# A change to a kernel

A Trainium2 kernel in Tile. Each change is traced through the code before it is run; then its result is given, and at the end why.

## The inputs

From the reference program:

~~~python
D_MODEL = 2048
BATCH = 1
SEQ = 1024
DEPTH = 1
GRID_W = 64
CTX_LEN = 256
N_MIXERS = 2
N_HEADS = 16
HEAD_DIM = D_MODEL // N_HEADS
NA_MAX_ROWS = 8
NA_COLS = 16
CONV_WIDTH = 3
N_EXPERTS = 16
EC_FACTOR = 2
D_FF_EXPERT = D_MODEL // 2
N_MOD = 6
RMS_EPS = 1e-6
NEG_INF = -1e30
N_CONV_LAYERS = (DEPTH + N_MIXERS - 1) // N_MIXERS
N_NA_LAYERS = DEPTH // N_MIXERS
kernel_name = "hybrid_shortconv_natten_ecmoe_dit"
_drawn_inputs = setup_inputs
def setup_inputs(seed: int = 0) -> dict:
    key = jax.random.key(seed)
    ks = jax.random.split(key, 20)
    D, F, E = D_MODEL, D_FF_EXPERT, N_EXPERTS
    nrm = jax.random.normal
    return {
        'x': nrm(ks[0], (BATCH, SEQ, D), jnp.float32),
        'c': nrm(ks[1], (BATCH, D), jnp.float32),
        'ctx': nrm(ks[2], (BATCH, CTX_LEN, D), jnp.float32),
        'c_ctx': nrm(ks[3], (D,), jnp.float32),
        'w_ada': nrm(ks[4], (DEPTH, D, N_MOD * D), jnp.float32) * (0.5 * D ** -0.5),
        'b_ada': nrm(ks[5], (DEPTH, N_MOD * D), jnp.float32) * 0.01,
        'norm_g': 1.0 + 0.02 * nrm(ks[6], (DEPTH, 2, D), jnp.float32),
        'conv_w_in': nrm(ks[7], (N_CONV_LAYERS, D, 3 * D), jnp.float32) * D ** -0.5,
        'conv_w': nrm(ks[8], (N_CONV_LAYERS, CONV_WIDTH, D), jnp.float32) * CONV_WIDTH ** -0.5,
        'conv_w_out': nrm(ks[9], (N_CONV_LAYERS, D, D), jnp.float32) * D ** -0.5,
        'attn_w_qkv': nrm(ks[10], (N_NA_LAYERS, D, 3 * D), jnp.float32) * D ** -0.5,
        'attn_w_out': nrm(ks[11], (N_NA_LAYERS, D, D), jnp.float32) * D ** -0.5,
        'attn_rpb': 0.1 * nrm(ks[12], (N_NA_LAYERS, N_HEADS, 2 * NA_MAX_ROWS - 1, 2 * NA_COLS - 1), jnp.float32),
        'w_router': nrm(ks[13], (DEPTH, D, E), jnp.float32) * D ** -0.5,
        'w1': nrm(ks[14], (DEPTH, E, D, F), jnp.float32) * D ** -0.5,
        'w3': nrm(ks[15], (DEPTH, E, D, F), jnp.float32) * D ** -0.5,
        'w2': nrm(ks[16], (DEPTH, E, F, D), jnp.float32) * F ** -0.5,
        'final_g': 1.0 + 0.02 * nrm(ks[17], (D,), jnp.float32),
    }
def setup_inputs(seed=0):
    import zlib
    import numpy as np
    out = dict(_drawn_inputs(seed))
    spreads = {}
    factors = {'b_ada': 3.645, 'norm_g': 3.933, 'final_g': 2.823}
    for name, (base, spread) in spreads.items():
        noise = np.random.default_rng([zlib.crc32(name.encode()), seed]).standard_normal(out[name].shape)
        drawn = base * np.exp(spread * noise) if base else spread * noise
        out[name] = __import__('jax').numpy.asarray(drawn.astype(out[name].dtype))
    for name, factor in factors.items():
        out[name] = (out[name] * factor).astype(out[name].dtype)
    return out
~~~

## The kernel

This version passes the check below. Parts that the changes do not touch are left out, as marked.

~~~python
from contextlib import ExitStack
import concourse.bass as bass
import concourse.tile as tile
from concourse import mybir
from concourse._compat import with_exitstack
F32 = mybir.dt.float32
F32R = mybir.dt.float32r
BF16 = mybir.dt.bfloat16
I32 = mybir.dt.int32
AF = mybir.ActivationFunctionType
OP = mybir.AluOpType
AX = mybir.AxisListType
P = 128
N = 1024
D = 2048
E = 16
F = 1024
CAP = 128
NC_ = N // P
# ... lines 20 to 26 stand in the diff
@with_exitstack
def hybrid_layer(ctx: ExitStack, tc: tile.TileContext, x, c, w_ada, b_ada, norm_g, w_in, w_conv, w_out,
                 w_router, w1, w3, w2, final_g, out):
    nc = tc.nc
    x = x.rearrange("b n d -> (b n) d")
    out = out.rearrange("b n d -> (b n) d")
    consts = ctx.enter_context(tc.tile_pool(name="consts", bufs=1))
    slots = ctx.enter_context(tc.tile_pool(name="slots", bufs=4))
    scratch = ctx.enter_context(tc.tile_pool(name="scratch", bufs=1, space=bass.MemoryType.DRAM))
    psum = ctx.enter_context(tc.tile_pool(name="psum", bufs=2, space=bass.MemoryType.PSUM))
    ctx.enter_context(tc.manual_schedule())
    def slot(dtype=F32, name="s", tag="s"):
# ... lines 39 to 46 stand in the diff
        return psum.tile([P, 512], F32, name="tr", tag="tr", bufs=2)
    mm = nc.tensor.matmul
    def v3(t, b=128):
        return t.rearrange("p (a b) -> p a b", b=b)
    def split(raw, hi=None, lo=None):
        hi = part("hi") if hi is None else hi
        lo = part("lo") if lo is None else lo
        nc.scalar.copy(hi, raw)
        nc.vector.tensor_sub(lo, raw, hi.bitcast(F32))
        return hi, lo
    def rsqrt(y, v):
        nc.gpsimd.tensor_tensor(y, v, mhalf.to_broadcast([P, v.shape[1]]), op=OP.pow)
# ... lines 59 to 61 left out
    nc.vector.tensor_scalar(ident, iot, 0.0, None, op0=OP.is_equal)
    before = consts.tile([P, P], BF16, name="before")
    nc.vector.tensor_scalar(before, iot, 0.0, None, op0=OP.is_gt)
# ... lines 65 to 75 left out
    wp = work.enter_context(tc.tile_pool(name="work", bufs=2))
    rows = slot(name="rows", tag="w")[:, :P]
    nc.scalar.dma_start(rows[0:16], dram(c, 0, [P, 16], [1, P]))
    nc.scalar.dma_start(rows[16:48], dram(norm_g, 0, [P, 32], [1, P]))
    nc.scalar.dma_start(rows[48:96], dram(w_conv, 0, [P, 48], [1, P]))
    nc.scalar.dma_start(rows[96:128], dram(b_ada, 0, [P, 32], [1, P]))
    wr = consts.tile([P, KD, E], F32, name="wr")
    nc.scalar.dma_start(wr, dram(w_router, 0, [E, P], [P * E, KD], [1, E]))
    cols = consts.tile([P, P], F32, name="cols")
    silu_c = consts.tile([P, KD], F32, name="silu_c")
# ... lines 86 to 88 left out
    def wc(i, j):
        return cols[:, 48 + 16 * i + j:49 + 16 * i + j]
    rows2 = slot(name="rows2", tag="w")[:16, :P]
    nc.scalar.dma_start(rows2, dram(final_g, 0, [P, 16], [1, P]))
    fgc = consts.tile([P, KD], F32, name="fgc")
    def columns():
# ... lines 95 to 97 left out
        nc.scalar.activation(silu_c, cols[:, 0:16], AF.Silu)
        nc.vector.tensor_scalar(cols[:, 112:128], cols[:, 112:128], 1.0, None, op0=OP.add)
# ... lines 100 to 103 left out
    def spread(dst, col, b):
        ps = tr_bank()
        for i in range(4):
            nc.tensor.transpose(ps[:, i * P:(i + 1) * P], col[:, 4 * b + i:4 * b + i + 1].to_broadcast([P, P]), ident)
        nc.scalar.copy(dst, ps)
    G1 = consts.tile([P, KD], F32, name="G1")
    S1 = consts.tile([P, KD], F32, name="S1")
    G2 = consts.tile([P, KD], F32, name="G2")
    S2 = consts.tile([P, KD], F32, name="S2")
# ... lines 113 to 119 stand in the diff
                                  dram(w_ada, (2 * r + a) * P * 6 * D + g * 256, [6 * D, P], [D, 2], [1, 256]))
        else:
# ... lines 122 to 152 stand in the diff
        m, q = divmod(g, 4)
        if m == 2:
            ps = tr_bank()
            mm(ps[0:1], ones, acc, start=True, stop=True)
            row = acc[0:1]
            nc.scalar.copy(row, ps[0:1])
            nc.gpsimd.dma_start(mods[:, q * 512:(q + 1) * 512], row)
            return
        first = g not in wa_ps
        ps = wa_ps.pop(g, None)
        if first:
            ps = tr_bank()
        for b in range(4):
            mm(ps[:, b:b + 1], acc[:, b * P:(b + 1) * P], ones, start=first and b == 0, stop=True,
               skip_group_check=True)
        if g < 8:
            d2 = slice(2 * g, 2 * g + 2)
            nc.vector.tensor_add(S1[:, d2], ps[:, 0:2], ba1[:, d2])
            nc.vector.tensor_add(G1[:, d2], ps[:, 2:4], ba2[:, d2])
            nc.vector.tensor_mul(G1[:, d2], G1[:, d2], ng1[:, d2])
            return
        s = slice(4 * q, 4 * q + 4)
        if m == 4:
            nc.vector.scalar_tensor_tensor(G2[:, s], ps[:, :4], 1.0, ng2[:, s], op0=OP.add, op1=OP.mult)
# ... lines 177 to 196 stand in the diff
        for hf in range(2):
            nc.sync.dma_start(xrow[c_][hf], x[c_ * P:(c_ + 1) * P, hf * 1024:(hf + 1) * 1024])
    LA1 = 8
    for i in range(LA1):
        wa_load(i, "s")
    ss = consts.tile([P, NC_, 4], F32, name="ss")
    xT = {}
    xs = scratch.tile([8, P, N], F32, name="xs")
    def x_stats(c_):
        for hf in range(2):
            sq = slot(name="sq", tag="w")
            nc.scalar.activation(sq, xrow[c_][hf], AF.Square, accum_out=ss[:, c_, hf:hf + 1])
        v = ss[:, c_, 2:3]
        nc.vector.tensor_add(v, ss[:, c_, 0:1], ss[:, c_, 1:2])
        nc.vector.tensor_scalar(v, v, 1.0 / D, EPS, op0=OP.mult, op1=OP.add)
        rsqrt(ss[:, c_, 3:4], v)
    def x_scale(c_):
        for hf in range(2):
            nc.vector.tensor_scalar(xrow[c_][hf], xrow[c_][hf], ss[:, c_, 3:4], None, op0=OP.mult)
    def x_transpose(c_):
        for q in range(4):
            ps = acc_bank()
            for i in range(4):
# ... lines 220 to 226 stand in the diff
            else:
                nc.vector.tensor_copy(t, v3(ps))
            if c_ % 2 and q > 1:
                nc.gpsimd.dma_start(xs[4 * q - 8:4 * q - 4, :, (c_ - 1) * P:(c_ + 1) * P].rearrange("k p t -> p k t"),
                                    v3(xT.pop((q, c_ // 2)), 256))
        xrow[c_] = None
# ... lines 233 to 236 left out
    for c_ in range(NC_):
        if c_ + 2 < NC_:
            x_stats(c_ + 2)
        if c_ + 1 < NC_:
            x_scale(c_ + 1)
        x_transpose(c_)
    S = {}
    def cols_of(j):
        return S1[:, j:j + 1], G1[:, j:j + 1]
    def h_start(j):
        out_ = []
        for k in (2 * j, 2 * j + 1):
            b, g = cols_of(k)
            t = slot(name="hT", tag="s" if j < 2 else "c")
            for i in range(4):
                nc.scalar.activation(t[:, i * 256:(i + 1) * 256], v3(xT[k // 4, i], 256)[:, k % 4], AF.Identity,
                                     bias=b, scale=g)
            out_.append(t)
        if j % 2:
# ... lines 256 to 273 stand in the diff
        L, H = slice(0, 512), slice(512, 1024)
        raw, tl = {}, {}
        def two(name):
            tl[name] = slot(F32R, "sh"), slot(F32R, "sl")
            return tl[name]
        def a11():
            t = slot(F32R, "sa")
            nc.scalar.copy(t[:, L], ev[:, L])
            nc.vector.tensor_sub(t[:, H], ev[:, L], t[:, L].bitcast(F32))
            S[1, q] = t[:, L], t[:, H]
        def half(name, src, i, keys):
            if i == 0:
                two(name)
            hi, lo = tl[name]
            s = H if i else L
            nc.scalar.copy(hi[:, s], src[:, s])
            nc.vector.tensor_sub(lo[:, s], src[:, s], hi[:, s].bitcast(F32))
            S[keys[i], q] = hi[:, s], lo[:, s]
        def s12(i):
            if i == 0:
                raw[0] = slot(name="sr", tag=tag)
                nc.vector.tensor_add(raw[0][:, L], ev[:, H], od[:, H])
            else:
                nc.vector.tensor_sub(raw[0][:, H], raw[0][:, L], ev[:, L])
            half("12", raw[0], i, (5, 6))
        def s34(i):
            if i == 0:
                raw[1] = slot(name="sr", tag=tag)
                nc.vector.tensor_sub(raw[1][:, L], ev[:, L], ev[:, H])
            else:
                nc.vector.tensor_sub(raw[1][:, H], od[:, L], raw[0][:, H])
            half("34", raw[1], i, (7, 3))
# ... lines 306 to 355 stand in the diff
            sh, sl = S[p, q]
            c = slice(q * P, (q + 1) * P)
            for i, (w, a) in enumerate(((wh, sh), (wh, sl), (wl, sh))):
                mm(bank, w[:, c], a, start=start and q == qs[0] and i == 0, stop=q == qs[-1] and i == 2,
                   skip_group_check=True)
        if qs[-1] == NQ - 1:
            parts.pop((u, p))
# ... lines 363 to 403 stand in the diff
            bk = banks[b]
# ... lines 405 to 423 stand in the diff
            if q == 0:
                wide_bank[p] = tr_bank() if p == ORDER[-1] else acc_bank()
            product(u, p, wide_bank[p], (q,), q == 0)
    def wide_done(u):
        L, H = slice(0, 512), slice(512, 1024)
        c1, c2 = out_tiles(u)
        bk = wide_bank
        nc.scalar.copy(c1[:, L], bk[1])
        nc.vector.tensor_add(c2[:, L], bk[6], c1[:, L])
        nc.vector.tensor_add(c1[:, H], bk[7], c2[:, L])
        nc.vector.tensor_add(c1[:, L], bk[2], c1[:, L])
        nc.vector.tensor_add(c2[:, H], bk[5], c1[:, H])
        nc.vector.tensor_add(c2[:, L], bk[5], c2[:, L])
# ... lines 437 to 443 stand in the diff
        if g:
            wa_sum(g - 1)
            todo_s = s_steps(g - 1, h_start(g - 1), "s" if g < 3 else "c")
        for r in range(8):
            if g < 4:
                wa_step(8 * g + r, ON_PE)
                if 8 * g + r + LA1 < 32:
                    wa_load(8 * g + r + LA1, "s")
            if g == 0 and r == 4:
                w_load(0)
            if g == 1 and r == 4:
                w_load(1)
            if g == 1 and r > 0:
                produce(0, r - 1)
            if r > 1 - (g == 4) and todo_s:
                todo_s.pop(0)()
        while todo_s:
# ... lines 461 to 510 stand in the diff
    wo_n = [0, 0]
    def wo_load():
        i = wo_n[0]
        if i >= len(wo_seq):
            return
        pt, q, kp = wo_seq[i]
        t = slot(name="woraw", tag="s" if i < 4 else "a")
        nc.sync.dma_start(v3(t, 512), dram(w_out, 2 * kp * P * D + q * 512, [D, P], [P * D, 2], [1, 512]))
        wraw[i] = t
        wo_n[0] += 1
    def wo_split():
# ... lines 522 to 524 left out
        wo[wo_seq[i]] = split(wraw.pop(i))
# ... lines 526 to 528 left out
    def z_load(pt, i):
        c0, n = PARTS[pt]
        t = slot(name="zraw")[:, :zk(pt) * n * P]
        nc.sync.dma_start(v3(t, n * P), zd[i * zk(pt):(i + 1) * zk(pt), :, c0 * P:(c0 + n) * P]
                          .rearrange("k p t -> p k t"))
        zraw[pt, i] = t
    def z_split(pt, i):
        raw = zraw.pop((pt, i))
        w = zk(pt) * PARTS[pt][1] * P
        if pt == 0 and i == 0:
            hi, lo = own("xg", F32R, "hi"), own("xg", F32R, "lo")
        else:
            hi, lo = slot(F32R, "hi"), slot(F32R, "lo")
        zhl[pt, i] = split(raw, hi[:, :w], lo[:, :w])
    def x_load(pt, q):
        c0, n = PARTS[pt]
        xq_t[pt, q] = []
        for i in range(0, n, 2):
            m = min(2, n - i)
            t = slot(name="xq")[:, :m * 512]
            nc.sync.dma_start(v3(t, 512), dram(x, (c0 + i) * P * D + q * 512, [D, P], [P * D, m], [1, 512]))
# ... lines 550 to 552 left out
        pre.append((lambda kp=kp: z_load(0, kp)))
# ... lines 554 to 556 left out
            pre.append(wo_load)
        if kp in (4, 5):
            pre.append(wo_split)
    pre.append(lambda: z_split(0, 6))
    pre.append(lambda: x_load(0, 0))
    def pre_hook(n):
# ... lines 563 to 574 stand in the diff
    work.close()
    mp = ctx.enter_context(tc.tile_pool(name="moe", bufs=2))
    p2 = ctx.enter_context(ExitStack())
    wrp = consts.tile([P, KD, E], F32, name="wrp")
    nc.vector.tensor_tensor(wrp, wr, G2[:, :, None].to_broadcast([P, KD, E]), op=OP.mult)
    rbias = consts.tile([P, E], F32, name="rbias")
    rbias_row = consts.tile([1, E], F32, name="rbias_row")
    ps = tr_bank()
    for k in range(KD):
        mm(ps[:1, :E], S2[:, k:k + 1], wr[:, k], start=k == 0, stop=k == KD - 1)
    nc.vector.tensor_copy(rbias_row, ps[:1, :E])
    def spread_bias():
        ps = tr_bank()
        mm(ps[:, :E], ones_row, rbias_row, start=True, stop=True)
        nc.vector.tensor_copy(rbias, ps[:, :E])
    g1b = [own("y", name="g1b") for _ in range(2)]
    for i in range(2):
        nc.gpsimd.dma_start(g1b[i], mods[:, i * 1024:(i + 1) * 1024].to_broadcast([P, 1024]))
    x1d = [scratch.tile([N, 1024], F32, name=f"x1d{i}") for i in range(2)]
    accd = [scratch.tile([N, 1024], F32, name=f"accd{i}") for i in range(2)]
    def out_mm(bank, pt, i, q, k):
# ... lines 596 to 598 left out
        zs = slice((k % kz) * n * P + i * P, (k % kz) * n * P + (i + 1) * P)
        ws = slice((k % 2) * 512, (k % 2 + 1) * 512)
        mm(bank, zh[:, zs], wh[:, ws], start=k == 0, stop=False)
        mm(bank, zh[:, zs], wl[:, ws], start=False, stop=False)
        mm(bank, zl[:, zs], wh[:, ws], start=False, stop=k == KD - 1)
# ... lines 604 to 610 left out
        pt = 0 if ch < 3 else 1 if ch < 6 else 2
        return pt, ch - PARTS[pt][0]
    def xblock(ch, q):
        pt, i = part_of(ch)
        return xq_t[pt, q][i // 2][:, (i % 2) * 512:(i % 2 + 1) * 512]
    def out_evac(bank, ch, q):
        t = slot(name="tmp", tag="c")[:, :512]
# ... lines 618 to 620 left out
    def out_square(ch, q):
        t = slot(name="tmp", tag="c")[:, :512]
        nc.scalar.activation(t, xblock(ch, q), AF.Square, accum_out=ss2[:, ch, q:q + 1])
    def x1_store(pt, q):
        c0, n = PARTS[pt]
        for dst in (x1d, accd):
            for i in range(0, n, 2):
                m = min(2, n - i)
                r0 = (c0 + i) * P
                nc.gpsimd.dma_start(dst[q // 2][r0:r0 + m * P, (q % 2) * 512:(q % 2 + 1) * 512]
                                    .rearrange("(c p) d -> p c d", p=P),
                                    v3(xq_t[pt, q][i // 2], 512))
    def out_transpose(ch, q):
# ... lines 634 to 637 left out
        xT = slot(name="x1T", tag="w")[:, :512]
        nc.scalar.copy(xT, ps)
        return xT
    def out_logits(ch, q, xT):
        pt, i0 = part_of(ch)
        if pt not in lbank:
            lbank[pt] = acc_bank()
        for i in range(4):
            k = 4 * q + i
            mm(lbank[pt][:, i0 * E:(i0 + 1) * E], xT[:, i * P:(i + 1) * P], wrp[:, k],
               start=i0 == 0 and k == 0, stop=k == KD - 1, skip_group_check=True)
    log_todo = []
    def router_step():
        if log_todo:
            out_logits(*log_todo.pop(0))
        if todo:
            t = todo.pop(0)
            log_todo.append((*t, out_transpose(*t)))
    warm = consts.tile([P, 1], F32, name="warm")
    def rms2(pt):
        c0, n = PARTS[pt]
        v = sm[:, 0, :n]
        nc.vector.tensor_reduce(v, ss2[:, c0:c0 + n], axis=AX.X, op=OP.add)
        nc.vector.tensor_scalar(v, v, 1.0 / D, EPS, op0=OP.mult, op1=OP.add)
        rsqrt(r2[:, c0:c0 + n], v)
        nc.scalar.activation(warm, ones, AF.Exp)
    def softmax(pt):
        c0, n = PARTS[pt]
        r = r2[:, c0:c0 + n, None].to_broadcast([P, n, E])
        l3 = lg[:, :n]
        a = aff[:, c0:c0 + n]
        m, d = sm[:, 2, :n], sm[:, 3, :n]
        nc.vector.tensor_mul(l3, lbank[pt][:, :n * E].rearrange("p (c e) -> p c e", e=E), r)
        nc.vector.tensor_add(l3, l3, rbias[:, None, :].to_broadcast([P, n, E]))
        nc.vector.tensor_reduce(m, l3, axis=AX.X, op=OP.max)
        nc.vector.tensor_sub(l3, l3, m[:, :, None].to_broadcast([P, n, E]))
        nc.scalar.activation(l3, l3, AF.Exp)
        nc.vector.tensor_reduce(d, l3, axis=AX.X, op=OP.add)
        nc.vector.reciprocal(d, d)
        nc.vector.tensor_mul(a, l3, d[:, :, None].to_broadcast([P, n, E]))
# ... lines 678 to 698 left out
        while key not in wo:
            wo_load()
            wo_split()
    todo = []
    h2 = {}
    def out_part(pt, hooks):
        c0, n = PARTS[pt]
        kz = zk(pt)
        for q in range(4):
# ... lines 708 to 751 left out
            else:
                for i in range(n):
                    out_evac(bk[i], c0 + i, q)
                    out_square(c0 + i, q)
                    todo.append((c0 + i, q))
            x1_store(pt, q)
    chunks = []
    def up_chunks(e):
        for k in range(KD):
            for w in (w1, w3):
# ... lines 762 to 779 left out
    def c_load(tag="s"):
# ... lines 781 to 783 left out
        src, off, stride, _ = chunks[i]
        t = slot(name="craw", tag=tag)
        nc.sync.dma_start(t, dram(src, off, [stride, P], [1, 1024]))
        craw[i] = t
        nload[0] += 1
    def c_split():
# ... lines 790 to 792 left out
        if not is_nat(i):
            chl[i] = split(craw.pop(i))
        nsplit[0] += 1
    rows_e, rank_ps, rank_n = {}, {}, {}
    def rank_rows(e, c0, c1):
        if c0 == 0:
            rows_e[e] = slot(name="arow")
        for b in range(c0 // 4, (c1 + 3) // 4):
            lo, hi = max(c0, 4 * b), min(c1, 4 * b + 4)
            ps = tr_bank()
            for ch in range(lo, hi):
                nc.tensor.transpose(ps[:, (ch - 4 * b) * P:(ch - 4 * b + 1) * P],
                                    aff[:, ch, e:e + 1].to_broadcast([P, P]), ident)
            nc.scalar.copy(rows_e[e][:, lo * P:hi * P], ps[:, (lo - 4 * b) * P:(hi - 4 * b) * P])
    def rank_part(e, src, t0, t1):
# ... lines 808 to 811 left out
        a = aff[:, src, e:e + 1]
        g = slots.tile([P, 2048], BF16, name="cmp", tag="s", bufs=TAGS["s"])
        m = min(max(src + 1, t0), t1)
        if m > t0:
            nc.vector.tensor_scalar(g[:, t0 * P:m * P], row[:, t0 * P:m * P], a, None, op0=OP.is_lt)
        if t1 > m:
            nc.vector.tensor_scalar(g[:, m * P:t1 * P], row[:, m * P:t1 * P], a, None, op0=OP.is_le)
        own = t0 <= src < t1
        if own:
            nc.vector.scalar_tensor_tensor(g[:, N:N + P], row[:, src * P:(src + 1) * P], a, before,
                                           op0=OP.is_equal, op1=OP.mult)
        todo_mm = [(t, g[:, t * P:(t + 1) * P]) for t in range(t0, t1)]
        if own:
            todo_mm.append((src, g[:, N:N + P]))
        def count():
            for t, w in todo_mm:
                mm(ps[:, t:t + 1], w, ones_b[:, :1], start=rank_n[e] == 0, stop=True, skip_group_check=True)
# ... lines 829 to 831 left out
    def rank_flush():
        while rank_todo:
            rank_todo.pop(0)()
# ... lines 835 to 837 left out
    def prefetch(n, limit):
        for _ in range(n):
            if nload[0] < limit:
                c_load()
    hooks = {(0, 5): [spread_bias]}
    for q in range(4):
        for k in range(1, 16, 2):
            hooks.setdefault((q, k), []).append(lambda: wa_next(192, 2))
    out_part(0, hooks)
    hooks = {(0, 1): [lambda: rms2(0)], (0, 12): [lambda: softmax(0)]}
    for q in range(3):
        hooks.setdefault((q, 13), []).append(lambda: prefetch(2, K0))
    for i, f in enumerate(top_rounds(0)):
        hooks.setdefault((1 + i // 8, 2 * (i % 8)), []).append(f)
    out_part(1, hooks)
    hooks = {(0, 1): [lambda: rms2(1)], (0, 12): [lambda: softmax(1)], (1, 0): [lambda: rank_rows(0, 0, 6)]}
    for c_ in range(6):
        hooks.setdefault((1, 2 * c_ + 2), []).append(lambda c_=c_: rank_part(0, c_, 0, 6))
        hooks.setdefault((1, 2 * c_ + 4), []).insert(0, rank_flush)
    for i, f in enumerate(top_rounds(1)):
        hooks.setdefault((2 + i // 9, 1 + i % 9), []).append(f)
    for q in range(4):
        for k in range(1, 16, 2):
            hooks.setdefault((q, k), []).append(lambda q=q, k=k: prefetch(1 if k % 4 == 3 else q // 3,
# ... lines 862 to 867 left out
    def aux_put(i, v):
        nc.gpsimd.tensor_copy(aux[:, :, :, i], v)
        nc.gpsimd.tensor_tensor(aux[:, :, :, i + 1], v, aux[:, :, :, i].bitcast(F32), op=OP.subtract)
    out_part(2, hooks)
    rms2(2)
    while log_todo:
        out_logits(*log_todo.pop(0))
    softmax(2)
    aux_put(3, r2[:, :, None].to_broadcast([P, NC_, E]))
    aux_put(1, aff)
    while nload[0] < K1 + K2:
# ... lines 879 to 884 left out
    def place_1():
# ... lines 886 to 889 left out
        nc.vector.tensor_tensor(ge[:, 0], aff, tb, op=OP.is_gt)
        nc.vector.tensor_tensor(ge[:, 1], aff, tb, op=OP.is_equal)
    def place_2():
        pt = tr_bank()
        for k in range(NC_):
            mm(pt[:, :E], ones_b, ge[:, 0, k], start=k == 0, stop=k == NC_ - 1)
        nc.vector.tensor_scalar(need, pt[:, :E], -1.0, float(CAP), op0=OP.mult, op1=OP.add)
        pf = tr_bank()
        pf4 = pf[:, :2 * NC_ * E].rearrange("p (m c e) -> p m c e", m=2, c=NC_)
        for m in range(2):
            mm(pf4[:, m], before, ge[:, m], start=True, stop=False)
            for t in range(1, NC_):
                mm(pf4[:, m, t:], ones_b, ge[:, m, :NC_ - t], start=False, stop=t == NC_ - 1)
        nb = need[:, None, :].to_broadcast([P, NC_, E])
        nc.vector.tensor_tensor(sel, pf4[:, 1], nb, op=OP.is_lt)
        nc.vector.tensor_mul(sel, sel, ge[:, 1])
        nc.vector.tensor_add(sel, sel, ge[:, 0])
        nc.vector.tensor_tensor(pos_all, pf4[:, 1], nb, op=OP.min)
        nc.vector.tensor_add(pos_all, pf4[:, 0], pos_all)
        nc.vector.scalar_tensor_tensor(pos_all, pos_all, 1.0, sel, op0=OP.add, op1=OP.mult)
        nc.vector.tensor_scalar(pos_all, pos_all, -1.0, None, op0=OP.add)
    info, xg, oh_t = {}, {}, {}
    def select(e):
        if e == 0:
            pos = rank_ps.pop(e)[:, :NC_]
        else:
            pos = pos_all[:, :, e]
        oh = slot(F32R, "oh", "w")
        oh_t[e] = oh
        ps = tr_bank()
        for b in range(2):
            nc.vector.tensor_tensor(v3(oh)[:, 4 * b:4 * b + 4], slot_ids[:, None, :].to_broadcast([P, 4, P]),
                                    pos[:, 4 * b:4 * b + 4, None].to_broadcast([P, 4, P]), op=OP.is_equal)
            for k in range(4 * b, 4 * b + 4):
                mm(ps[:, :6], oh[:, k * P:(k + 1) * P], aux[:, k, e], start=k == 0, stop=k == NC_ - 1)
# ... lines 925 to 932 left out
    def gather(e):
        idx = info[e][1]
        xg[e] = [half_rows("xg") for _ in range(2)]
# ... lines 936 to 938 left out
    def gathered(e, hf):
        g = xg[e][hf]
        if e:
            nc.scalar.activation(g, g, AF.Copy, scale=info[e][0][:, 3:4])
# ... lines 943 to 945 left out
    def xe_part(e, b, quick=False):
# ... lines 947 to 950 left out
        t, hi, lo = xe[e][b // 2]
# ... lines 952 to 969 left out
        for i in range(4):
            k = 4 * b + i
            s = slice((k % 8) * P, (k % 8 + 1) * P)
            nc.scalar.activation(t[:, s], ps[:, i * P:(i + 1) * P], AF.Identity, bias=S2[:, k:k + 1],
                                 scale=G2[:, k:k + 1])
# ... lines 975 to 994 left out
    def hid_part(e, b):
        if b == 0:
            hT2[e] = (slot(F32R, "hh"), slot(F32R, "hl"))
        hh, hl = hT2[e]
# ... lines 999 to 1013 left out
        for _ in range(2):
# ... lines 1015 to 1029 left out
    def seg_down(e, hooks, emit):
        hh, hl = hT2[e]
# ... lines 1032 to 1046 left out
    def down_scatter(e, hooks):
        def emit(hf, yb):
            y = y_evac(e, hf, yb)
            nc.gpsimd.indirect_dma_start(out=accd[hf][:, :],
                                         out_offset=bass.IndirectOffsetOnAxis(ap=info[e][1][:, :1], axis=0),
                                         in_=y, in_offset=None, compute_op=OP.add)
        seg_down(e, hooks, emit)
    rank_rows(0, 6, 8)
    for c_ in (6, 7, 0, 1, 2, 3, 4, 5):
# ... lines 1056 to 1061 left out
    for _ in range(SL):
        c_split()
    for _ in range(NR0):
        rounds.pop(0)()
    for _ in range(2):
# ... lines 1067 to 1103 left out
    L = E - 1
# ... lines 1105 to 1213 left out
        args.append(nc.dram_tensor(name, a.shape, mybir.dt.from_np(a.dtype), kind="ExternalInput").ap())
# ... lines 1215 to 1219 left out
~~~

## The check

Each version is built for the chip and then run in the instruction-level simulator with its race detector on. The run must end, and the outputs must be finite and agree with the reference within bounds. A version can fail by a data race, a semaphore race, a deadlock, NaN or inf, wrong values, a read of memory that it has not written, or a refusal by the build. The simulator fills memory that was never written with NaN and refuses most reads of bytes that still belong to an earlier tile. Tile gives a tile its slot at its first write; tiles of one tag take their slots in the order in which the code first writes them, while other ready work may be reordered; a deadlock over slots is found when the kernel is built.

## Change 1, to the kernel above

~~~diff
--- before.py
+++ after.py
@@ -20,7 +20,7 @@
 KD = D // P
 KF = F // P
 EPS = 1e-6
-TAGS = {"s": 28, "p": 9, "w": 4, "c": 4, "a": 3}
+TAGS = {"s": 28, "p": 7, "w": 4, "c": 4, "a": 5}
 NQ = 4
 def dram(t, offset, *dims):
     return bass.AP(tensor=t.tensor, offset=t.offset + offset, ap=[list(d) for d in dims])
@@ -39,8 +39,12 @@
         return slots.tile([P, 1024], dtype, name=name, tag=tag, bufs=TAGS[tag])
     def own(tag, dtype=F32, name=None):
         return slot(dtype, name or tag, {"y": "c", "xg": "w"}[tag])
+    part_n = [None]
     def part(name):
-        return slot(F32R, name, "p")
+        if part_n[0] is None:
+            return slot(F32R, name, "p")
+        part_n[0] = (part_n[0] + 1) % 9
+        return slot(F32R, name, "p" if part_n[0] < 7 else "a")
     def acc_bank():
         return psum.tile([P, 512], F32, name="acc", tag="acc", bufs=6)
     def tr_bank():
@@ -113,7 +117,7 @@
     wa_raw = {}
     def wa_load(i, tag):
         g, r = divmod(i, 8)
-        t = slot(name="wa", tag=tag)
+        t = slot(name="wa", tag=tag) if isinstance(tag, str) else tag
         if g < 8:
             for a in range(2):
                 nc.sync.dma_start(t[:, a * 512:(a + 1) * 512].rearrange("p (m b) -> p m b", m=2),
@@ -122,31 +126,35 @@
             m, q = divmod(g, 4)
             col = m * D + q * 512
             if r == 0:
-                a = wp.tile([P, 512], F32, name="ada_acc") if g < 20 else slot(name="ada_acc", tag="w")[:, :512]
+                a = wp.tile([P, 512], F32, name="ada_acc") if g < 20 else slot(name="ada_acc")[:, :512]
                 nc.gpsimd.memset(a, 0.0)
                 nc.gpsimd.dma_start(a[0:1], dram(b_ada, col, [512, 1], [1, 512]))
                 wa_acc[g] = a
             nc.sync.dma_start(v3(t, 512), dram(w_ada, r * 2 * P * 6 * D + col, [6 * D, P], [P * 6 * D, 2], [1, 512]))
         wa_raw[i] = t
     wa_acc, wa_ps = {}, {}
-    def wa_step(i, on_pe=()):
+    def wa_part(i, a, on_pe=()):
         g, r = divmod(i, 8)
-        if r == 0 and g < 8:
+        if r == 0 and a == 0 and g < 8:
             wa_acc[g] = wp.tile([P, 512], F32, name="ada_acc")
             if on_pe:
                 wa_ps[g] = tr_bank()
         acc = wa_acc[g]
-        t = v3(wa_raw.pop(i), 512)
-        for a in range(2):
-            k = 2 * r + a
-            if k in on_pe:
-                for b in range(4):
-                    mm(wa_ps[g][:, b:b + 1], t[:, a, b * P:(b + 1) * P], silu_c[:, k:k + 1],
-                       start=k == on_pe[0] and b == 0, stop=False, skip_group_check=True)
-            elif k == 0 and g < 8:
-                nc.vector.tensor_scalar(acc, t[:, a], silu_c[:, k:k + 1], None, op0=OP.mult)
-            else:
-                nc.vector.scalar_tensor_tensor(acc, t[:, a], silu_c[:, k:k + 1], acc, op0=OP.mult, op1=OP.add)
+        t = v3(wa_raw[i], 512)
+        k = 2 * r + a
+        if k in on_pe:
+            for b in range(4):
+                mm(wa_ps[g][:, b:b + 1], t[:, a, b * P:(b + 1) * P], silu_c[:, k:k + 1],
+                   start=k == on_pe[0] and b == 0, stop=False, skip_group_check=True)
+        elif k == 0 and g < 8:
+            nc.vector.tensor_scalar(acc, t[:, a], silu_c[:, k:k + 1], None, op0=OP.mult)
+        else:
+            nc.vector.scalar_tensor_tensor(acc, t[:, a], silu_c[:, k:k + 1], acc, op0=OP.mult, op1=OP.add)
+        if a == 1:
+            wa_raw.pop(i)
+    def wa_step(i, on_pe=()):
+        wa_part(i, 0, on_pe)
+        wa_part(i, 1, on_pe)
     mods = scratch.tile([1, D], F32, name="mods")
     def wa_sum(g):
         acc = wa_acc.pop(g)
@@ -177,20 +185,33 @@
         else:
             nc.vector.tensor_copy((S2 if m == 3 else g2c)[:, s], ps[:, :4])
     wa_n = [32, 32]
+    wa_bufs, sums = [], []
     def wa_ahead(n, upto):
         while wa_n[0] < min(wa_n[1] + n, upto):
-            wa_load(wa_n[0], "a" if wa_n[0] < 160 else "s")
+            i = wa_n[0]
+            if i % 8 == 0 and len(wa_acc) > 1 and sums:
+                wa_sum(sums.pop(0)[0])
+            wa_load(i, "a" if i < 112 else "s" if i >= 160 else wa_bufs[i % len(wa_bufs)])
             wa_n[0] += 1
+    def wa_half(i, a, ahead, upto):
+        wa_part(i, a)
+        if a:
+            wa_n[1] = i + 1
+            if i % 8 == 7:
+                sums.append([i // 8, 6 if i < 160 else 1])
+            wa_ahead(ahead, upto)
+    def sum_step():
+        for e in sums:
+            e[1] -= 1
+        if sums and sums[0][1] <= 0:
+            wa_sum(sums.pop(0)[0])
     def wa_next(upto, ahead):
+        sum_step()
         i = wa_n[1]
-        if i >= upto:
-            return
-        wa_ahead(1, upto)
-        wa_step(i)
-        wa_n[1] += 1
-        if i % 8 == 7:
-            wa_sum(i // 8)
-        wa_ahead(ahead, upto)
+        if i < upto:
+            wa_ahead(1, upto)
+            for a in range(2):
+                wa_half(i, a, ahead, upto)
     xrow = []
     for c_ in range(NC_):
         xrow.append([slot(name="xrow") for _ in range(2)])
@@ -220,7 +241,7 @@
                 k = (4 * q + i) % 8
                 nc.tensor.transpose(ps[:, i * P:(i + 1) * P], xrow[c_][q // 2][:, k * P:(k + 1) * P], ident)
             if c_ % 2 == 0:
-                xT[q, c_ // 2] = slot(name="xT", tag="c" if q == 0 else "p" if q > 1 or c_ == 6 else "a")
+                xT[q, c_ // 2] = slot(name="xT", tag="c" if q == 0 else "p" if q > 1 else "a")
             t = v3(xT[q, c_ // 2], 256)[:, :, (c_ % 2) * P:(c_ % 2 + 1) * P]
             if q == 1 or (q == 3 and c_ % 2):
                 nc.scalar.copy(t, v3(ps))
@@ -256,18 +277,52 @@
             for i in range(4):
                 xT.pop((j // 2, i))
         return out_
-    def h_load(j):
-        out_ = []
-        for k in (2 * j, 2 * j + 1):
-            t = slot(name="hT", tag="c" if j % 2 else "a")
-            nc.sync.dma_start(t, xs[k - 8])
-            out_.append(t)
-        return out_
-    def h_again(j, tt):
-        for k, t in zip((2 * j, 2 * j + 1), tt):
-            b, g = cols_of(k)
-            nc.scalar.activation(t, t, AF.Identity, bias=b, scale=g)
-        return tt
+    KEYS = {1: 0, 2: 1, 4: 2, 3: 3, 5: 4, 6: 5, 7: 6}
+    sd = scratch.tile([4, 14, P, 512], F32, name="sd")
+    def sd_at(j, k0, part, k1=None):
+        a = 2 * KEYS[k0] + part
+        b = a + 1 if k1 is None else 2 * KEYS[k1] + part
+        return dram(sd, ((j - 4) * 14 + a) * P * 512, [512, P], [(b - a) * P * 512, 2], [1, 512])
+    def job(j):
+        L, H = slice(0, 512), slice(512, 1024)
+        tt = []
+        def load():
+            for k in (2 * j, 2 * j + 1):
+                t = slot(name="hT", tag="a")
+                nc.sync.dma_start(t, xs[k - 8])
+                tt.append(t)
+        def modulate():
+            for k, t in zip((2 * j, 2 * j + 1), tt):
+                b, g = cols_of(k)
+                nc.scalar.activation(t, t, AF.Identity, bias=b, scale=g)
+            t = slot(F32R, "sa", "a")
+            nc.scalar.copy(t[:, L], tt[0][:, L])
+            nc.vector.tensor_sub(t[:, H], tt[0][:, L], t[:, L].bitcast(F32))
+            nc.gpsimd.dma_start(sd_at(j, 1, 0), v3(t.bitcast(F32), 512))
+        def both(i, k0, k1):
+            hi, lo = split(tt[i], slot(F32R, "sh", "a"), slot(F32R, "sl", "a"))
+            for part, t in enumerate((hi, lo)):
+                nc.gpsimd.dma_start(sd_at(j, k0, part, k1), v3(t.bitcast(F32), 512))
+        def op(o, d, a, b):
+            (di, ds), (ai, as_), (bi, bs) = d, a, b
+            nc.vector.tensor_tensor(tt[di][:, ds], tt[ai][:, as_], tt[bi][:, bs], op=o)
+        eL, eH, oL, oH = (0, L), (0, H), (1, L), (1, H)
+        return load, [(0.7, modulate), (1.3, lambda: both(1, 2, 4)),
+                      (0.7, lambda: op(OP.add, oH, eH, oH)), (0.7, lambda: op(OP.subtract, eH, eL, eH)),
+                      (0.7, lambda: op(OP.subtract, eL, oH, eL)), (0.7, lambda: op(OP.subtract, oL, oL, eL)),
+                      (1.3, lambda: both(0, 6, 7)), (1.3, lambda: (both(1, 3, 5), tt.clear()))]
+    def s_load(j, k0, k1, tag="s"):
+        q = j % NQ
+        if k1 is None:
+            t = slot(F32R, "sa", tag)
+            nc.sync.dma_start(v3(t.bitcast(F32), 512), sd_at(j, k0, 0))
+            return {(k0, q): (t[:, :512], t[:, 512:])}
+        hl = []
+        for part in range(2):
+            t = slot(F32R, "sh", tag)
+            nc.sync.dma_start(v3(t.bitcast(F32), 512), sd_at(j, k0, part, k1))
+            hl.append(t)
+        return {(k0, q): tuple(t[:, :512] for t in hl), (k1, q): tuple(t[:, 512:] for t in hl)}
     def s_steps(j, tt, tag):
         ev, od = tt
         q = j % NQ
@@ -306,50 +361,44 @@
         return [a11, lambda: s12(0), lambda: s12(1), lambda: half("o", od, 0, (2, 4)), lambda: s34(0),
                 lambda: s34(1), lambda: half("o", od, 1, (2, 4))]
     ORDER = (1, 5, 6, 2, 7, 3, 4)
+    ORDER2 = (1, 5, 6, 7, 3, 2, 4)
     NU = 24
     units = [(ph, jp, pt) for ph in range(2) for jp in range(8) for pt in range(3)]
-    wraw, parts = {}, {}
+    win, parts = {}, {}
     def w_load(u):
         if u >= len(units):
             return
         ph, jp, pt = units[u]
         col = (2, 1, 0)[pt] * D + jp * 256
-        wraw[u] = []
+        win[u] = []
         for kh in range(2):
-            t = slot(name="wraw", tag="w")
+            t = slot(name="win", tag="w")
             nc.sync.dma_start(v3(t, 256), dram(w_in, (8 * ph + kh) * P * 3 * D + col,
                                                [3 * D, P], [2 * P * 3 * D, NQ], [1, 256]))
-            wraw[u].append(t)
-    tsum = {}
+            win[u].append(t)
+    def views(u):
+        w0, w1 = (t.rearrange("p (q n c) -> p q n c", q=NQ, n=2) for t in win[u])
+        return w0[:, :, 0], w0[:, :, 1], w1[:, :, 0], w1[:, :, 1]
+    def source(u, p):
+        b11, b12, b21, b22 = views(u)
+        return {1: b11, 2: b21, 3: b22, 4: b21, 5: b11, 6: b11, 7: b12}[p]
+    def make_sum(u, p):
+        b11, b12, b21, b22 = views(u)
+        if p in (4, 5, 6, 7):
+            a, b = {5: (b12, b11), 6: (b22, b11), 7: (b22, b12), 4: (b21, b11)}[p]
+            nc.vector.tensor_sub(source(u, p), a, b)
+    def make_hi(u, p):
+        t = part("wp")
+        parts[u, p] = t[:, :512], t[:, 512:]
+        nc.scalar.copy(v3(t[:, :512]), source(u, p))
+    def make_lo(u, p):
+        hi, lo = parts[u, p]
+        nc.vector.tensor_sub(v3(lo), source(u, p), v3(hi).bitcast(F32))
+        if p == 4:
+            win.pop(u)
     def produce(u, s):
-        if u >= len(units):
-            return
-        w0, w1 = (t.rearrange("p (q n c) -> p q n c", q=NQ, n=2) for t in wraw[u])
-        b11, b12, b21, b22 = w0[:, :, 0], w0[:, :, 1], w1[:, :, 0], w1[:, :, 1]
-        p = ORDER[s]
-        if p in (5, 7):
-            t = slot(name="tsum", tag="p")
-            if p == 5:
-                tsum[u] = t
-            else:
-                tsum[u, 1] = t
-            src = v3(t[:, :512])
-            nc.vector.tensor_sub(src, b12 if p == 5 else b22, b11 if p == 5 else b12)
-        elif p == 6:
-            src = v3(tsum[u][:, 512:])
-            nc.vector.tensor_sub(src, b22, v3(tsum[u][:, :512]))
-        elif p == 4:
-            src = v3(tsum.pop((u, 1))[:, 512:])
-            nc.vector.tensor_sub(src, b21, v3(tsum.pop(u)[:, 512:]))
-        else:
-            src = {1: b11, 2: b21, 3: b22}[p]
-        t = part("wp")
-        hi, lo = t[:, :512], t[:, 512:]
-        nc.scalar.copy(v3(hi), src)
-        nc.vector.tensor_sub(v3(lo), src, v3(hi).bitcast(F32))
-        parts[u, p] = hi, lo
-        if s == 6:
-            wraw.pop(u)
+        for f in (make_sum, make_hi, make_lo):
+            f(u, ORDER[s])
     def product(u, p, bank, qs, start):
         wh, wl = parts[u, p]
         for q in qs:
@@ -363,41 +412,42 @@
     part_sums = scratch.tile([NU, 2, P, N], F32, name="psums")
     zd = scratch.tile([KD, P, N], F32, name="zd")
     conv = {}
+    bt = []
     def out_tiles(u):
-        tag = "a" if units[u][0] and units[u][2] == 2 else "c"
-        return slot(name="c1", tag=tag), slot(name="c2", tag=tag)
-    def unit_done(u, c1, c2):
+        if units[u][0] and units[u][2] == 2:
+            return bt[0], bt[1]
+        return slot(name="c1", tag="c"), slot(name="c2", tag="c")
+    def unit_done(u, i, t):
         ph, jp, pt = units[u]
         if ph == 0:
-            for i, t in enumerate((c1, c2)):
-                nc.gpsimd.dma_start(part_sums[u, i], t)
+            nc.gpsimd.dma_start(part_sums[u, i], t)
             return
-        for i, t in enumerate((c1, c2)):
-            nc.gpsimd.dma_start(t, part_sums[u - NU, i], accum_op=OP.add)
-        conv[pt] = c1, c2
-        if pt == 1:
-            late.extend([lambda: gate(jp), lambda: taps(jp, 0), lambda: taps(jp, 1)])
-        elif pt == 2:
-            late.append(lambda: emit(jp))
-    late = []
-    def gate(jp):
-        for i in range(2):
-            u, c = conv[0][i], conv[1][i]
-            nc.vector.tensor_mul(u, c, u)
-            nc.scalar.activation(c, u, AF.Copy, scale=wc(1, 2 * jp + i))
-    def taps(jp, i):
+        nc.gpsimd.dma_start(t, part_sums[u - NU, i], accum_op=OP.add)
+        conv.setdefault(pt, {})[i] = t
+    def gate(jp, i):
+        u, c = conv[0][i], conv[1][i]
+        nc.vector.tensor_mul(u, c, u)
+        nc.scalar.activation(c, u, AF.Copy, scale=wc(1, 2 * jp + i))
+    def tap(jp, i, k):
         u, t, j = conv[0][i], conv[1][i], 2 * jp + i
-        nc.vector.scalar_tensor_tensor(t[:, 1:], u[:, :N - 1], wc(0, j), t[:, 1:], op0=OP.mult, op1=OP.add)
-        nc.vector.scalar_tensor_tensor(t[:, :N - 1], u[:, 1:], wc(2, j), t[:, :N - 1], op0=OP.mult, op1=OP.add)
-    def emit(jp):
-        for i in range(2):
-            t, b = conv[1][i], conv[2][i]
-            nc.vector.tensor_mul(t, b, t)
-            nc.gpsimd.dma_start(zd[2 * jp + i], t)
-    def steady(u, hooks):
+        if k:
+            nc.vector.scalar_tensor_tensor(t[:, :N - 1], u[:, 1:], wc(2, j), t[:, :N - 1], op0=OP.mult, op1=OP.add)
+            conv[0].pop(i)
+        else:
+            nc.vector.scalar_tensor_tensor(t[:, 1:], u[:, :N - 1], wc(0, j), t[:, 1:], op0=OP.mult, op1=OP.add)
+    def emit(jp, i):
+        t, b = conv[1].pop(i), conv[2].pop(i)
+        nc.vector.tensor_mul(t, b, t)
+        nc.gpsimd.dma_start(zd[2 * jp + i], t)
+    def order_of(u):
+        return ORDER2 if u == NU else ORDER
+    L, H = slice(0, 512), slice(512, 1024)
+    def steady(u, beside):
+        order, nxt = order_of(u), order_of(u + 1)
         c1, c2 = None, None
         banks = {}
-        for s, p in enumerate(ORDER):
+        more = u + 1 < len(units)
+        for s, p in enumerate(order):
             b = {1: "y", 5: "z", 6: "y", 2: "x", 7: "y", 3: "z", 4: "y"}[p]
             if p in (1, 5, 2):
                 banks[b] = acc_bank()
@@ -405,19 +455,31 @@
             product(u, p, bk, range(NQ), p in (1, 5, 2))
             if p == 1:
                 c1, c2 = out_tiles(u)
-            L, H = slice(0, 512), slice(512, 1024)
+            if s:
+                if more:
+                    make_lo(u + 1, nxt[s - 1])
+            else:
+                if (u, 4) in lo_todo:
+                    make_lo(u, 4)
+                if u + 2 < len(units):
+                    w_load(u + 2)
+            if more:
+                make_sum(u + 1, nxt[s])
+            beside(u, s)
             if p in (1, 5, 6, 4):
                 dst = {1: c1[:, L], 5: c2[:, H], 6: c2[:, L], 4: c1[:, H]}[p]
                 nc.scalar.copy(dst, bk)
             else:
                 dst = {2: c1[:, L], 7: c2[:, H], 3: c2[:, L]}[p]
                 nc.vector.tensor_add(dst, bk, dst)
-            produce(u + 1, s)
-            if s == 6 and u + 3 != NU + 1:
-                w_load(u + 3)
-            for f in hooks.get(s, ()):
-                f()
-        unit_done(u, c1, c2)
+            if more:
+                make_hi(u + 1, nxt[s])
+                if s == 6:
+                    lo_todo.add((u + 1, 4))
+            if p == 3:
+                unit_done(u, 1, c2)
+        unit_done(u, 0, c1)
+    lo_todo = set()
     wide_bank = {}
     def wide_pair(u, q, prods=ORDER):
         for p in prods:
@@ -437,7 +499,8 @@
         nc.vector.tensor_add(c2[:, L], bk[3], c2[:, L])
         nc.vector.tensor_add(c1[:, H], bk[4], c1[:, H])
         bk.clear()
-        unit_done(u, c1, c2)
+        unit_done(u, 0, c1)
+        unit_done(u, 1, c2)
     ON_PE = (1, 3, 5, 7, 9, 11, 12, 13, 14, 15)
     todo_s = []
     for g in range(5):
@@ -461,50 +524,79 @@
             todo_s.pop(0)()
         if g:
             wide_pair(0, g - 1)
-    wa_ahead(2, 112)
     wide_done(0)
     for s in range(7):
         produce(1, s)
     w_load(2)
-    w_load(3)
-    goal = [32.0]
-    def background(rate, upto, ahead):
-        goal[0] = min(goal[0] + rate, upto)
-        while wa_n[1] < int(goal[0] + 1e-6):
-            wa_next(upto, ahead)
-    def run_late():
-        if late:
-            late.pop(0)()
-    def hooks_of(rate, upto, ahead):
-        h = {s: [lambda: background(rate, upto, ahead)] for s in range(7)}
-        for s in (3, 4, 5):
-            h[s].append(run_late)
-        return h
+    todo, credit = [], [0.0]
+    def background(us):
+        credit[0] = min(credit[0] + us, 2.6)
+        while todo and todo[0][0] <= credit[0]:
+            cost, f = todo.pop(0)
+            credit[0] -= cost
+            f()
+    def wa_todo(i0, i1, ahead):
+        todo.append((0, lambda: wa_ahead(ahead, i1)))
+        for _ in range(3 if i0 > 32 else 0):
+            todo.append((1.0, lambda: None))
+        for i in range(i0, i1):
+            for a in range(2):
+                todo.append((0.75, lambda i=i, a=a: wa_half(i, a, ahead, i1)))
+    at = (64, 76, 88, 100, 112)
+    wa_todo(32, 64, 3)
+    for j in range(4, 8):
+        load, steps = job(j)
+        todo.insert(len(todo) - 8, (0, load))
+        todo.extend(steps)
+        wa_todo(at[j - 4], at[j - 3], 3)
+    FREE = (2.0, 1.3, 1.3, 1.3, 0.7, 1.3, 1.3)
+    def first_half(u, s):
+        sum_step()
+        background(FREE[s] * 0.86)
     for u in range(1, NU - 1):
-        steady(u, hooks_of(80 / 150, 112, 2))
-    tt = [h_load(4), h_load(5)]
-    todo_s = []
-    for q in range(4):
-        wide_pair(NU - 1, q)
-        if q == 3:
-            wide_done(NU - 1)
-            for s in range(7):
-                produce(NU, s)
-        for f in s_steps(4 + q, h_again(4 + q, tt.pop(0)), "w"):
-            f()
-        if q < 2:
-            tt.append(h_load(6 + q))
-    w_load(NU + 1)
-    wa_ahead(1, 160)
-    for q in range(4):
-        wide_pair(NU, q)
-    wide_done(NU)
-    for s in range(7):
-        produce(NU + 1, s)
-    w_load(NU + 2)
-    w_load(NU + 3)
-    for u in range(NU + 1, 2 * NU - 1):
-        steady(u, hooks_of(48 / 146, 160, 1))
+        steady(u, first_half)
+    print("left", len(todo), len(sums))
+    while todo:
+        todo.pop(0)[1]()
+    while sums:
+        sum_step()
+    early = {}
+    def change(u, s):
+        p = ORDER[s]
+        if p == 1:
+            for j in (4, 5):
+                early.update(s_load(j, 2, 4, "a"))
+        for p_, k0, k1 in ((1, 1, None), (6, 5, 6), (3, 3, 7), (4, 2, 4)):
+            if p == p_:
+                for q in range(NQ):
+                    S.pop((k0, q))
+                    S.pop((k1, q), None)
+                for j in range(4, 8):
+                    if p != 4 or j > 5:
+                        S.update(s_load(j, k0, k1))
+        if p == 4:
+            S.update(early)
+            early.clear()
+    steady(NU - 1, change)
+    wa_bufs += [slot(name="wa"), slot(name="wa"), slot(name="wa", tag="a")]
+    bt += [slot(name="bt") for _ in range(2)]
+    wa_todo(112, 160, 3)
+    def second_half(u, s):
+        ph, jp, pt = units[u]
+        sum_step()
+        if pt == 2:
+            for f in {2: [(gate, 1)], 3: [(gate, 0)], 5: [(tap, 1, 0)], 6: [(tap, 1, 1)]}.get(s, ()):
+                f[0](jp, *f[1:])
+        elif pt == 0 and jp:
+            for f in {0: [(tap, 0, 0), (tap, 0, 1)], 3: [(emit, 1)], 5: [(emit, 0)]}.get(s, ()):
+                f[0](jp - 1, *f[1:])
+        if pt == 1 or pt == 0 and s not in (0, 3, 5):
+            background(FREE[s] * 0.86)
+    for u in range(NU, 2 * NU - 1):
+        steady(u, second_half)
+    print("left", len(todo), len(sums))
+    while todo:
+        todo.pop(0)[1]()
     PARTS = ((0, 3), (3, 3), (6, 2))
     wo_seq = [(pt, q, kp) for pt in range(3) for q in range(4) for kp in range(8)]
     wraw, wo, zraw, zhl, xq_t = {}, {}, {}, {}, {}
@@ -563,12 +655,20 @@
         for _ in range(n):
             if pre:
                 pre.pop(0)()
-    h = hooks_of(1, 160, 1)
-    for s in range(1, 7):
-        h[s].append(lambda s=s: pre_hook(4 if s > 2 else 2))
-    steady(2 * NU - 1, h)
-    while late:
-        late.pop(0)()
+    def last_unit(u, s):
+        sum_step()
+        for f in {2: [(gate, 1)], 3: [(gate, 0)], 4: [(tap, 1, 0), (tap, 1, 1)], 5: [(tap, 0, 0), (tap, 0, 1)]}.get(s, ()):
+            f[0](7, *f[1:])
+        pre_hook((0, 2, 2, 4, 4, 4, 4)[s])
+    steady(2 * NU - 1, last_unit)
+    while sums:
+        sum_step()
+    for i in (1, 0):
+        emit(7, i)
+    part_n[0] = 0
+    wa_bufs.clear()
+    bt.clear()
+    S.clear()
     while pre:
         pre.pop(0)()
     z_load(0, 7)
~~~

### Trace

1. The diff, in order:
   - `TAGS`: "p" goes 9 to 7 and "a" 3 to 5.
   - `part` can rotate over "p" and "a".
   - `wa_load` accepts a ready tile. The `ada_acc` of g >= 20 moves from "w" to "s".
   - `wa_step` is cut into `wa_part` halves.
   - `wa_next` defers its `wa_sum` through the list `sums`.
   - `xT` for q = 1 is always "a".
   - `job`, `sd` and `s_load` store the S operands of j 4..7 in DRAM and read them back.
   - The `tsum` tiles are replaced by sums in place in `win`.
   - `steady`, `gate`, `tap` and `emit` are split up. `ORDER2` is used for unit 24.
   - Units 23 and 24 leave the wide path.
   - The last unit and the clearing of lists change.

2. Sizes. The slots were 28+9+4+4+3 = 48 and are 28+7+4+4+5 = 48, each [P, 1024] in 4-byte elements. SBUF does not grow. The pool `wp` is as before.

3. Do the in-place sums keep the values?
   - Product 5 sets b11 to b12-b11 and product 6 sets b11 to b22-b11. Product 7 sets b12 to b22-b12, and product 4 sets b21 to b21-b11. These equal the old `tsum` expressions.
   - `make_lo(u + 1, nxt[s - 1])` precedes `make_sum(u + 1, nxt[s])`, so the low part of 5 reads b11 before 6 overwrites it.
   - In `ORDER2`, 2 still precedes 4. Closed.

4. Is the low part of product 4 written before use? At s = 6 only `make_hi` runs and `lo_todo` receives (u+1, 4). The next unit runs `make_lo(u, 4)` at s = 0, and its product 4 comes at s = 6. `w_load(u + 2)` follows that last read of `win[u]`, so the four "w" slots suffice. For unit 47, `steady(46)` has added the entry. Closed.

5. Tag "p": seven parts per unit. `make_hi(u + 1, nxt[s])` follows `product(u, order[s])`, the last reader of one part. Seven slots hold the rotation, through the change to `ORDER2` as well.

6. Tag "a" in the first half. Before i = 60, loads 60, 61 and 62 hold three slots and `load` takes two. Load 63 needs the slot of 60, whose readers come earlier. A job then holds two slots plus `sa`, `sh` and `sl`, these three released by stores emitted in order. Five is enough.

7. Does `job` store the right operands? `both(1, 2, 4)` stores od L and H. Then oH = eH+oH (5), eH = eL-eH (7), eL = oH-eL (6), oL = oL-eL (3). `both(0, 6, 7)` and `both(1, 3, 5)` match the halves. `sd_at(j, 2, part, 4)` spans blocks 2+part and 4+part, and `s_load` reads with the same function. The largest block index is 13 of 14. In bounds.

8. Tag "s" at the change, unit 23:
   - At p = 1, four `sa` tiles are reloaded and four `early` tiles go to "a".
   - At p = 6 eight are reloaded, at p = 3 eight, at p = 4 four, so "s" holds 24.
   - Two of `wa_bufs` and two of `bt` make 28. The third of `wa_bufs` makes "a" five.
   - Load i+3 refills `wa_bufs[i % 3]` after half a = 1 of i. Closed.

9. Tag "c" in the second half. `conv[0]` and `conv[1]` fill four slots. `tap(jp, 1, 1)` ends the use of `conv[0][1]` at s = 6 of pt 2, and the tap of i = 0 ends at s = 0 of the next pt 0, before that unit's `c1` copy. Emits at s = 3 and 5 free `conv[1]` before pt 1. `bt` is rewritten at pt 2, after both emits. Closed.

10. Last unit: are `wo_load` slots available? Product 1 and the finished `wa_bufs` leave room in "s" for the first loads. "a" has one free slot until product 4 at s = 6. The middle of the `pre` list is left out. The printed lines show no step ahead of product 4 that needs a later "a" load. No fault is shown.

11. Does every deferred sum run? Before, `wa_next` ran `wa_sum(i // 8)` in the call that finished a group. Now `wa_half` appends `[i // 8, 6 if i < 160 else 1]`, and only `sum_step` or the guard in `wa_load` takes it off. In the first half, `while sums: sum_step()` flushes. After unit 47 another such loop flushes groups up to 19. These close.

12. Remaining groups 20..23: i = 160..191, 32 loads. Before `out_part(0, hooks)`, wa_n[1] is 160, because `while todo` drains `wa_todo(112, 160, 3)`. The hooks are four q times k = 1, 3, ..., 15, which is 32 calls of `wa_next(192, 2)`.
   - Call 1: `sum_step()` finds nothing, then i = 160 runs.
   - Call 8: i = 167 appends [20, 1]. Call 9 decrements it to 0 and runs `wa_sum(20)`.
   - Call 16 appends 21 and call 17 sums it. Call 24 appends 22 and call 25 sums it.
   - Call 32: `sum_step()` comes first with an empty list, then i = 191 appends [23, 1]. No call 33 follows.

13. Could something else flush group 23? The load guard needs a later load with i % 8 == 0, and `upto` is 192. No printed line after `out_part(0, hooks)` calls `sum_step` or `wa_next`. Lines outside the diff cannot name `sum_step` or `sums`, which are new. A left-out line could call `wa_next` again, but none is shown.

14. What is lost? divmod(23, 4) = (5, 3), so s = slice(12, 16), and the branch `(S2 if m == 3 else g2c)[:, s]` would write `g2c[:, 12:16]`. That is the last quarter of the second gate vector. In the printed code this `tensor_copy` is the only writer. The consumer is in left-out lines, but a gate built for all of D = 2048 needs 16 columns. Those four columns hold no written data, so the simulator's fill is read and carried toward the output.

15. Weighing. Slots, sums in place and the DRAM round trip close. The missing `wa_sum(23)` happens on every schedule, since it is a count of Python calls. Forecast: a read of never-written `g2c` columns, which could also be reported as NaN. The slot pressure of step 10 is only a possibility.

Verdict before the run: it reads memory that it has not written, or goes out of bounds (chance of passing: 12 in 100).

### Result

The version produced NaN or inf.

~~~text
NonfiniteError: tr_12077 has 65536 nan elements, 100%
~~~

## Trying a fix

Steps 12 to 14 found it: `wa_sum(23)` never runs. The 65536 NaN elements of `tr_12077` fill one [128, 512] `tr` bank, likely `spread` of `g2c[:, 12:16]`. One more `sum_step`, after call 32, must flush group 23; no other group lacks its sum.

~~~diff
--- before.py
+++ after.py
@@ -944,4 +944,5 @@
         for k in range(1, 16, 2):
             hooks.setdefault((q, k), []).append(lambda: wa_next(192, 2))
+    hooks[3, 15].append(sum_step)
     out_part(0, hooks)
     hooks = {(0, 1): [lambda: rms2(0)], (0, 12): [lambda: softmax(0)]}
~~~

The appended hook runs straight after call 32, so [23, 1] falls to 0 and `wa_sum(23)` writes `g2c[:, 12:16]`. That is where the kernel before the change summed group 23, so the order of `tr` banks and the release of `ada_acc` there stay familiar. No tile is added. The remaining risk is a second fault that the NaN stop hid, such as wrong values or a race; the sums in place and the `sd` blocks were recounted and hold. Chance of passing: 85 in 100.

The patched version passed the check.

The run confirms the cure: with one more taker for `[23, 1]` the check passes; the patched version was not run on a chip. It gives up only the delay of group 23; the sums of 20 to 22 stay deferred. A `sum_step` just after `out_part(0, hooks)` would be another place, untested. "No tile is added" is false: `wa_sum(23)` takes one more `tr_bank()` than the failing version did.

## Why change 1 failed

The rule comes from the code: each deferred entry needs a later taker, and a queue served only at the start of a call cannot serve the entry which that call appends. In the kernel before the change, `if i % 8 == 7: wa_sum(i // 8)` ran in the same call, so the last group needed no call after it. A chip would be harmed too, since the code leaves the last 512 gate values to whatever the bytes held; not run.

The trace in hindsight. Steps 12 to 14 decided it, and step 15 allowed that the fault could be "reported as NaN", which is how it appeared.

Step 11 is false in "the guard in `wa_load`": the guard stands in `wa_ahead`. The count is unaffected, since no load follows 191. Step 4's "only `make_hi` runs" holds only of the two parts of product 4: at s = 6 its `make_sum` and the `make_lo` of the product before it run as well, and the step's conclusion stands.

Step 10 rested on left-out lines of the `pre` list, and step 14 on a left-out consumer. The result and the cure by `wa_sum(23)` bear out the consumer; that `tr_12077` is a bank of `spread` stays inferred, since that call is left out. The patched version keeps the tags and the `pre` scheme, so its pass clears the slot doubt for this check. Step 13 left open a further `wa_next` call in left-out lines; the NaN shows that none came before the columns were read.

To carry over. When work done at the end of a call is moved to the start of a later call, count the calls and check that the last entry still has a taker before its result is read.
